# A change to a kernel

A Trainium2 kernel in raw Bass for eight cores. Each change is traced through the code before it is run; then its result is given, and at the end why.

## The inputs

From the reference program:

~~~python
D_MODEL = 1024
BATCH = 8
SEQ = 8192
DEPTH = 1
HEAD_DIM = 64
ATTN_WIDTH = D_MODEL // 2
N_Q_HEADS = ATTN_WIDTH // HEAD_DIM
N_KV_HEADS = max(1, N_Q_HEADS // 4)
Q_PER_KV = N_Q_HEADS // N_KV_HEADS
KV_WIDTH = N_KV_HEADS * HEAD_DIM
WINDOW = 128
BLOCK = 128
GMLP_WIDTH = D_MODEL - ATTN_WIDTH
GMLP_GROUPS = GMLP_WIDTH // HEAD_DIM
GMLP_GROUP_DIM = GMLP_WIDTH // GMLP_GROUPS
CHUNK = 128
MIX_WIDTH = ATTN_WIDTH + GMLP_WIDTH
D_FF = 4 * D_MODEL
IN_WIDTH = ATTN_WIDTH + 2 * KV_WIDTH + 2 * GMLP_WIDTH
SPLITS = [ATTN_WIDTH, ATTN_WIDTH + KV_WIDTH, ATTN_WIDTH + 2 * KV_WIDTH,
          ATTN_WIDTH + 2 * KV_WIDTH + GMLP_WIDTH]
ALPHA = (2.0 * DEPTH) ** 0.25
BETA = (8.0 * DEPTH) ** -0.25
LN_EPS = 1e-5
NEG_INF = -1e30
kernel_name = "hybrid_swa_sgu_deepnorm_block"
def setup_inputs(seed: int = 0) -> dict:
    key = jax.random.key(seed)
    ks = jax.random.split(key, 16)
    f32 = jnp.float32
    L = DEPTH
    x = jax.random.normal(ks[0], (BATCH, SEQ, D_MODEL), f32)
    w_in = jax.random.normal(ks[1], (L, D_MODEL, IN_WIDTH), f32) * D_MODEL ** -0.5
    w_in = w_in.at[:, :, SPLITS[1]:SPLITS[2]].multiply(BETA)
    sink = 0.5 * jax.random.normal(ks[2], (L, N_Q_HEADS), f32)
    gmlp_ln_g = 1.0 + 0.05 * jax.random.normal(ks[3], (L, GMLP_WIDTH), f32)
    gmlp_ln_b = 0.02 * jax.random.normal(ks[4], (L, GMLP_WIDTH), f32)
    w_spatial = jax.random.normal(ks[5], (L, GMLP_GROUPS, CHUNK, CHUNK), f32) * CHUNK ** -0.5
    b_spatial = 1.0 + 0.1 * jax.random.normal(ks[6], (L, GMLP_GROUPS, CHUNK), f32)
    attn_norm_g = 1.0 + 0.05 * jax.random.normal(ks[7], (L, ATTN_WIDTH), f32)
    gmlp_norm_g = 1.0 + 0.05 * jax.random.normal(ks[8], (L, GMLP_WIDTH), f32)
    w_out = jax.random.normal(ks[9], (L, MIX_WIDTH, D_MODEL), f32) * (MIX_WIDTH ** -0.5 * BETA)
    ln1_g = 1.0 + 0.05 * jax.random.normal(ks[10], (L, D_MODEL), f32)
    ln1_b = 0.02 * jax.random.normal(ks[11], (L, D_MODEL), f32)
    w_ff1 = jax.random.normal(ks[12], (L, D_MODEL, D_FF), f32) * (D_MODEL ** -0.5 * BETA)
    w_ff2 = jax.random.normal(ks[13], (L, D_FF, D_MODEL), f32) * (D_FF ** -0.5 * BETA)
    ln2_g = 1.0 + 0.05 * jax.random.normal(ks[14], (L, D_MODEL), f32)
    ln2_b = 0.02 * jax.random.normal(ks[15], (L, D_MODEL), f32)
    return {"x": x, "w_in": w_in, "sink": sink, "gmlp_ln_g": gmlp_ln_g,
            "gmlp_ln_b": gmlp_ln_b, "w_spatial": w_spatial, "b_spatial": b_spatial,
            "attn_norm_g": attn_norm_g, "gmlp_norm_g": gmlp_norm_g, "w_out": w_out,
            "ln1_g": ln1_g, "ln1_b": ln1_b, "w_ff1": w_ff1, "w_ff2": w_ff2,
            "ln2_g": ln2_g, "ln2_b": ln2_b}
~~~

## The kernel

This version passes the check below. Parts that the changes do not touch are left out, as marked.

~~~python
import numpy as np
from contextlib import ExitStack
import concourse.bass as bass
import concourse.mybir as mybir
from concourse.bass_utils import run_bass_kernel_spmd
F32 = mybir.dt.float32
BF16 = mybir.dt.bfloat16
AF = mybir.ActivationFunctionType
ALU = mybir.AluOpType
AX = mybir.AxisListType
D = 1024
NH = 8
# ... lines 13 to 16 left out
EPS_A = EPS / (ALPHA * ALPHA)
EPS_R = 512.0 * EPS
SQ512 = 512.0 ** 0.5
# ... lines 20 to 29 stand in the diff
        self.off = 0
    def tile(self, name, dtype, shape):
        n = 1
        for s in shape:
            n *= s
        words = n if dtype == F32 else (n + 1) // 2
        self.off = (self.off + 7) // 8 * 8
        t = self.nc.alloc_sbuf_tensor_at(name, [128] + list(shape), dtype, offset=BASE + 4 * self.off)
        self.off += words
        assert self.off <= WORDS, (name, self.off)
        return t.ap()
    def tiles(self, name, dtype, shape, n):
        return [self.tile(f"{name}{i}", dtype, shape) for i in range(n)]
def flat2(ap):
    return ap.rearrange("p a b -> p (a b)")
def build_nc(T=SEQ):
    NB = T // 128
# ... lines 47 to 53 stand in the diff
        return nc.dram_tensor(name, shape, F32, kind="ExternalInput").ap()
    x = din("x", [T, D])
    xt_in = din("xt", [T, D])
# ... lines 57 to 67 left out
    w_out = din("w_out", [D, D])
    ln1_g = din("ln1_g", [1, D])
    ln1_b = din("ln1_b", [1, D])
    w_ff1 = din("w_ff1", [8, 128, 4096])
    w_ff2 = din("w_ff2", [8, 128, 4096])
    ln2_g = din("ln2_g", [1, D])
    ln2_b = din("ln2_b", [1, D])
    out = nc.dram_tensor("out", [T, D], F32, kind="ExternalOutput").ap()
# ... lines 76 to 81 stand in the diff
    stats = M.tile("stats", F32, [144])
    used = [0]
    def small(n):
# ... lines 85 to 91 left out
    stB, mvB, rstdB, nmrB = smalls(12), smalls(2), smalls(1), smalls(1)
    MIX0 = M.off
    w_in_q = M.tile("w_in_q", BF16, [8, 512])
# ... lines 95 to 106 stand in the diff
    gu_sb = M.tile("gu_sb", F32, [512])
    gv_sb = M.tile("gv_sb", F32, [512])
    vn = M.tiles("vn", BF16, [512], 2)
    sgu_f = M.tile("sgu_f", F32, [512])
    sgu_n = M.tiles("sgu_n", BF16, [512], 4)
# ... lines 112 to 117 stand in the diff
    MIX1 = M.off
    G1 = M.tile("G1", F32, [D])
    B1 = M.tile("B1", F32, [D])
    X1T1 = M.off + 2048
    x1T = M.tiles("x1T", BF16, [8, 512], 2)
    rl = M.tiles("rl", F32, [512], 2)
    hst = M.tiles("hst", BF16, [1024], 3)
    W1OFF = M.off
    w1q = M.tiles("w1q", BF16, [8, 512], 8)
    M.off = W1OFF
    wi_st = M.tiles("wi_st", F32, [2048], 8)
    M.off = X1T1
    st_x = M.tiles("st_x", F32, [1024], 2)
    M.off = W1OFF + 4 * 2048
    st_4 = M.tiles("st_4", F32, [1024], 8)
    slots = st_x + st_4[6:8] + st_4[4:6]
    wo_st = slots[0:4] + st_4[0:4]
    M.off = MIX1 - 1024
    tmpA = M.tile("tmpA", F32, [384])
# ... lines 137 to 172 stand in the diff
    psum = es.enter_context(nc.psum_tensor("psum", [128, 4096], F32))
    def bank(b):
        return psum[:, b * 512:(b + 1) * 512]
    psT = bank(0).bitcast(BF16).rearrange("p (c t) -> p c t", c=8)
    psM = bank(0)
    psA, psB = bank(1), bank(2)
    psS = [bank(3), bank(4)]
    psO = bank(5)[:, 0:260]
    psH = [bank(6), bank(7)]
    def sem(name):
        return es.enter_context(nc.semaphore(name))
    def sems(name, n):
        return [sem(f"{name}_{i}") for i in range(n)]
    q_mm, kv_mm, gu_mm, gv_mm, s_mm, pv_mm, sp_mm, tr_mm, mix_mm, f_mm, y_mm = (
        sem(n) for n in ("q_mm", "kv_mm", "gu_mm", "gv_mm", "s_mm", "pv_mm", "sp_mm", "tr_mm", "mix_mm", "f_mm", "y_mm"))
    wi_act, wi_dve, wo_act, wo_dve, w1_act, w1_dve, w1_pool = (
        sem(n) for n in ("wi_act", "wi_dve", "wo_act", "wo_dve", "w1_act", "w1_dve", "w1_pool"))
    qz_a, k_ev, v_ev, gelu_u, gelu_v, exp_a, sqs_a, sqa_a, relu_a, hsq_a, mixcp_a, esink_a, y_ap, warm_a = (
        sem(n) for n in ("qz_a", "k_ev", "v_ev", "gelu_u", "gelu_v", "exp_a", "sqs_a", "sqa_a", "relu_a", "hsq_a",
                         "mixcp_a", "esink_a", "y_ap", "warm_a"))
    c_dve, idn_d, bias_t, rsum_d, lb_d = (sem(n) for n in ("c_dve", "idn_d", "bias_t", "rsum_d", "lb_d"))
    qz_d, sb_d, bn6_d, mv_d, vn_d, sg1_d, sg2_d, sg3_d, sgn_d, den_d, rec_d, attn_d, an_d = (
        sem(n) for n in ("qz_d", "sb_d", "bn6_d", "mv_d", "vn_d", "sg1_d", "sg2_d", "sg3_d", "sgn_d", "den_d", "rec_d",
# ... lines 196 to 207 stand in the diff
    yl_in = sems("yl_in", 3)
    x1s_out = sems("x1s_out", 3)
    x1h_out = sems("x1h_out", 3)
    mixT_in = sems("mixT_in", 4)
# ... lines 212 to 217 stand in the diff
    yl_out = sem("yl_out")
    slopes = [2.0 ** (-(h + 1)) for h in range(NH)]
    unit_of = {}
# ... lines 221 to 241 stand in the diff
        return 3 * m + j
    def n_exp(m, j, h):
        return 2 * (3 * m + j - 1) + h + 1
# ... lines 245 to 300 left out
    def h_half(u):
        buf, done, n = h_slot(u)
        return buf.rearrange("p (s k t) -> p s k t", s=2, k=2)[:, :, u % 2, :], done, n
    def tensor(e):
        def q_part(b, ic):
# ... lines 306 to 314 left out
            for c in range(8):
                ins = e.matmul(psA[:, ic * 128:(ic + 1) * 128], lhsT=w_in_q[:, c, ic * 128:(ic + 1) * 128],
# ... lines 317 to 319 left out
        def kv(b):
# ... lines 321 to 328 left out
            for c in range(8):
                ins = e.matmul(psB[:, 128:256], lhsT=xT[b % 3][:, c, :], rhs=w_in_kv[:, c, 128:256],
                               start=(c == 0), stop=(c == 7))
            ins.then_inc(kv_mm, 1)
        def gu(b):
# ... lines 334 to 337 left out
            for c in range(8):
                ins = e.matmul(psA, lhsT=xT[b % 3][:, c, :], rhs=w_in_gu[:, c, :], start=(c == 0), stop=(c == 7))
            ins.then_inc(gu_mm, 1)
        def gv(b):
# ... lines 342 to 345 left out
            for c in range(8):
                ins = e.matmul(psB, lhsT=xT[b % 3][:, c, :], rhs=w_in_gv[:, c, :], start=(c == 0), stop=(c == 7))
            ins.then_inc(gv_mm, 1)
        def scores(m, j):
# ... lines 350 to 357 left out
            for h in range(2):
                ins = e.matmul(psS[h], lhsT=k[64 * h:64 * h + 64, :], rhs=qz[m % 2][64 * h:64 * h + 64, :],
                               start=True, stop=True)
            ins.then_inc(s_mm, 1)
        def values(m, h):
# ... lines 363 to 365 left out
            for i in range(4):
                for j in js(m):
                    ins = e.matmul(psO[:, i * 65:i * 65 + 65], lhsT=p_slot(m, j, h)[:, i * 128:(i + 1) * 128],
                                   rhs=vaug[:, (m - 1 + j) % 6, h, 0:65], start=(j == js(m)[0]), stop=(j == js(m)[-1]))
            ins.then_inc(pv_mm, 1)
        def spatial(b):
# ... lines 372 to 378 left out
            for g in range(8):
                ins = e.matmul(psM[:, g * 64:(g + 1) * 64], lhsT=wsT[:, g, :], rhs=vn[b % 2][:, g * 64:(g + 1) * 64],
                               start=True, stop=True)
            ins.then_inc(sp_mm, 1)
        def mix_transpose(m):
# ... lines 384 to 388 left out
            for c in range(8):
                src = attn_n[m % 2][:, c * 128:(c + 1) * 128] if c < 4 else sgu_n[m % 4][:, (c - 4) * 128:(c - 3) * 128]
                ins = e.transpose(psT[:, c, :], src, ident)
            ins.then_inc(tr_mm, 1)
        def mix(m, hf):
# ... lines 394 to 410 left out
            ps = psB if hf else psA
            for c in range(8):
                ins = e.matmul(ps, lhsT=mixT[m % 2][:, c, :], rhs=w_out_bf[:, c, hf * 512:(hf + 1) * 512],
                               start=(c == 0), stop=(c == 7))
            ins.then_inc(mix_mm, 1)
        def unit(u):
            if u is None:
                return
            j, fc = divmod(u, 32)
            if fc == 0:
                e.wait_ge(x1T_in[j % 2], 64 * (j // 2 + 1))
            if j == 0 and fc % 4 == 0:
                w1_ready(e, fc // 4)
            if u >= 2:
                e.wait_ge(relu_a, u - 1)
            for c in range(8):
                ins = e.matmul(psH[u % 2], lhsT=w1q[fc // 4][:, c, (fc % 4) * 128:(fc % 4 + 1) * 128],
                               rhs=x1T[j % 2][:, c, :], start=(c == 0), stop=(c == 7))
            ins.then_inc(f_mm, 1)
# ... lines 430 to 449 left out
        for t in range(TE, STEPS):
# ... lines 451 to 480 left out
            unit(unit_of.get((t, 5)))
            unit(unit_of.get((t, 6)))
# ... lines 483 to 494 stand in the diff
            lo, hi = hT[i % 2]
            s5, s1, s2 = hS[i % 2]
# ... lines 497 to 517 stand in the diff
            e.wait_ge(hs_d, 5 * i + 3)
# ... lines 519 to 525 stand in the diff
            e.wait_ge(yadd_d, 10 * i + 6)
            product(i, 3, lo[:, :, 128:256], W11p12, onto=True)
    def scalar(e):
# ... lines 529 to 532 left out
        def relu(u):
            if u is None:
                return
            e.wait_ge(f_mm, u + 1)
            if u >= 2 and u % 2 == 0:
                e.wait_ge(hsq_d, u // 2)
            elif u >= 2:
                e.wait_ge(hsq_a, u // 2)
            e.activation(out=rl[u % 2], in_=psH[u % 2], func=AF.Relu).then_inc(relu_a, 1)
        def square(u):
            if u is None or u % 2 == 0:
                return
            dst, done, n = h_half(u)
            e.wait_ge(relu_a, u + 1)
            if n:
                e.wait_ge(done, n)
            e.activation(out=dst, in_=rl[1].rearrange("p (s t) -> p s t", s=2), func=AF.Square).then_inc(hsq_a, 1)
        def expo(m, j, h):
            if j not in js(m):
                return
            e.wait_ge(sb_d, n_exp(m, j, h))
# ... lines 554 to 594 left out
        def mix_copy(m):
# ... lines 596 to 598 left out
            e.activation(out=mixT[m % 2], in_=psT, func=AF.Copy).then_inc(mixcp_a, 1)
        def gate_squares(t):
# ... lines 601 to 605 left out
            e.activation(out=sgu_n[t % 4], in_=sgu_f, func=AF.Square, accum_out=ssq_s[t % 2]).then_inc(sqs_a, 1)
        def attn_squares(m):
            e.wait_ge(attn_d, 2 * m + 2)
# ... lines 609 to 612 left out
            e.activation(out=attn_n[m % 2], in_=attn_f, func=AF.Square, accum_out=ssq_a[m % 2]).then_inc(sqa_a, 1)
        for t in range(TE):
# ... lines 615 to 627 left out
            gate_squares(t)
            expo(t, 1, 1)
# ... lines 630 to 636 stand in the diff
                w1_cast(k)
        for t in range(TE, STEPS):
            u = [unit_of.get((t, s)) for s in range(8)]
            relu(u[0])
            square(u[0])
            relu(u[1])
            if TE < t <= NB:
# ... lines 644 to 666 left out
            relu(u[6])
            if t < NB:
                gate_squares(t)
            square(u[6])
            if t < NB:
                expo(t, 0, 1)
            if t <= NB:
# ... lines 674 to 689 stand in the diff
                if s == 1 and n < NI:
                    e.wait_ge(y_mm, 7 * (n - 1))
                    for g in range(2):
                        e.dma_start(out=flat2(hT[n % 2][g]), in_=hsc[n, :, g * 4096:(g + 1) * 4096]
                                    ).then_inc(hT_in[2 * (n % 2) + g], 16)
# ... lines 695 to 698 left out
            if 3 <= n < NI:
                e.wait_ge(y_out[n % 3], 16 * (n // 3))
                e.dma_start(out=x1r[n % 3], in_=x1s[n * 256:(n + 1) * 256, :].rearrange("(s p) d -> p s d", p=128)
                            ).then_inc(x1r_in[n % 3], 16)
        i = NI - 1
        for s in range(2):
            e.wait_ge(yl2_d, 2 * s + 2)
            e.dma_start(out=out[i * 256 + s * 128:i * 256 + (s + 1) * 128, 512:1024],
                        in_=x1r[i % 3][:, s, 512:1024]).then_inc(yl_out, 16)
    def vector(e):
        def half(u):
            if u is None or u % 2:
                return
            dst, done, n = h_half(u)
            e.wait_ge(relu_a, u + 1)
            if n:
                e.wait_ge(done, n)
            r = rl[0].rearrange("p (s t) -> p s t", s=2)
            e.tensor_tensor(out=dst, in0=r, in1=r, op=ALU.mult).then_inc(hsq_d, 1)
# ... lines 718 to 840 left out
        for t in range(TE):
# ... lines 842 to 879 left out
            if t >= 2:
                ln1_scale(m)
# ... lines 882 to 888 stand in the diff
                w1_cast(k)
        for t in range(TE, STEPS):
            u = [unit_of.get((t, s)) for s in range(8)]
# ... lines 892 to 942 left out
                gate_scale(t)
            half(u[6])
# ... lines 945 to 958 stand in the diff
            s5, s1, s2 = hS[i % 2]
            todo = ((s5, a11, a12, ALU.add), (s1, a11, a22, ALU.add), (a12, a12, a22, ALU.subtract),
                    (s2, a21, a22, ALU.add), (a21, a21, a11, ALU.subtract))
            for k in range(first, after):
                if k == 0:
# ... lines 964 to 982 stand in the diff
            place = [yo[:, 0, 0:512], yo[:, 0, 512:1024], yo[:, 1, 0:512], yo[:, 1, 512:1024]]
            seen = [0, 0, 0, 0]
            def add(n, k, c, sign):
                if seen[c]:
                    e.wait_ge(yadd_d, 10 * i + seen[c])
                seen[c] = n
                e.scalar_tensor_tensor(out=place[c], in0=bank((5 * i + k) % 8), scalar=sign / ALPHA, in1=place[c],
                                       op0=ALU.mult, op1=ALU.add).then_inc(yadd_d, 1)
            def stats(n, s, hf):
                e.wait_ge(yadd_d, 10 * i + n)
                e.bn_stats(out=stB[s][:, hf * 6:(hf + 1) * 6], in_=place[2 * s + hf]).then_inc(bnB_d, 1)
# ... lines 994 to 996 left out
            def shift(s):
# ... lines 998 to 1000 left out
                e.scalar_tensor_tensor(out=nmrB[s], in0=mvB[s][:, 0:1], scalar=-1.0, in1=rstdB[s], op0=ALU.mult,
                                       op1=ALU.mult).then_inc(nmr_d, 1)
            def apply(s):
                e.wait_ge(mvB_d, 2 * i + s + 1)
                for hf in range(2):
                    sl = slice(hf * 512, (hf + 1) * 512)
                    e.scalar_tensor_tensor(out=yo[:, s, sl], in0=yo[:, s, sl], scalar=mvB[s][:, 0:1], in1=G2[:, sl],
                                           op0=ALU.subtract, op1=ALU.mult).then_inc(yl1_d, 1)
                e.wait_ge(rB, 2 * i + s + 1)
                for hf in range(2):
                    sl = slice(hf * 512, (hf + 1) * 512)
                    e.wait_ge(yl1_d, 2 * s + hf + 1)
# ... lines 1013 to 1051 left out
    def gpsimd(e):
# ... lines 1053 to 1104 left out
        for t in range(TE, STEPS):
            if t > TE:
                ln1_root(t - 3)
                x1_half(t - 3)
            if t < NB:
                gate_root(t)
                if t + 3 < NB:
                    x_load(t + 3)
# ... lines 1113 to 1142 stand in the diff
                if i >= 1:
                    e.wait_ge(y_ap, 2 * (i - 1) + s + 1)
# ... lines 1145 to 1152 left out
                e.tensor_tensor(out=y, in0=y, in1=G2, op=ALU.mult).then_inc(g2_p, 1)
                e.wait_ge(g2_p, 2 * i + s + 1)
                e.tensor_tensor(out=y, in0=y, in1=B2, op=ALU.add).then_inc(b2_p, 1)
    def sync(e):
        def store(u):
            if u is None or u % 2 == 0:
                return
            j, fc = divmod(u, 32)
            g = fc // 2
            buf, done, _ = h_slot(u)
            e.wait_ge(hsq_a, u // 2 + 1)
            e.wait_ge(hsq_d, u // 2 + 1)
            e.dma_start(out=hsc[2 * j:2 * j + 2, :, g * 512:(g + 1) * 512].rearrange("s p n -> p s n"),
                        in_=buf.rearrange("p (s n) -> p s n", s=2)).then_inc(done, 16)
# ... lines 1167 to 1176 left out
        def y_load(m):
# ... lines 1178 to 1182 left out
            elif m >= 3:
                e.wait_ge(x1s_out[m % 3], 16 * (m // 3))
                e.wait_ge(x1h_out[m % 3], 16 * (m // 3))
            e.dma_start(out=y, in_=x[m * 128:(m + 1) * 128, :]).then_inc(yl_in[m % 3], 16)
        def x1_turn(m):
            j, s = divmod(m, 4)
            e.wait_ge(x1h_out[m % 3], 16 * (m // 3 + 1))
            if j >= 2:
                e.wait_ge(f_mm, 32 * (j - 1))
            elif j == 1:
                wait_wo_cast(e, 0)
                wait_wo_cast(e, 1)
                wait_w1_cast(e, 30)
                wait_w1_cast(e, 31)
            e.dma_start_transpose(out=x1T[j % 2][:, :, s * 128:(s + 1) * 128], in_=x1h[m * 128:(m + 1) * 128, :]
                                  ).then_inc(x1T_in[j % 2], 16)
        for i in range(7):
            _, src, h = wi_parts[i]
            e.dma_start(out=wi_st[i], in_=src[:, h * 2048:(h + 1) * 2048]).then_inc(wi_in[i], 16)
# ... lines 1202 to 1208 left out
        for c in range(8):
            if c in (4, 5):
# ... lines 1211 to 1217 stand in the diff
            e.wait_ge(y2_d, m + 1)
            e.dma_start(out=x1s[m * 128:(m + 1) * 128, :], in_=ybuf[m % 3]).then_inc(x1s_out[m % 3], 16)
# ... lines 1220 to 1223 left out
        for t in range(TE):
            if t >= 3:
                x1_turn(t - 3)
                y_load(t)
            for k in w1_group.get(t, ()):
                if k + 6 < 32:
                    w1_load(k + 6)
# ... lines 1231 to 1253 stand in the diff
                    src = sgu_n[m % 4] if k else attn_n[m % 2]
                    e.wait_ge(*((sgn_d, m + 1) if k else (an_d, m + 1)))
                    e.wait_ge(mix_mm, 2 * (m - 2) + 2)
# ... lines 1257 to 1282 stand in the diff
            e.wait_ge(b2_p, 2 * i + 2)
            e.dma_start(out=out[i * 256:(i + 1) * 256, :].rearrange("(s p) d -> p s d", p=128), in_=x1r[i % 3]
                        ).then_inc(y_out[i % 3], 16)
        i = NI - 1
        for s in range(2):
            e.wait_ge(yl2_d, 2 * s + 1)
            e.dma_start(out=out[i * 256 + s * 128:i * 256 + (s + 1) * 128, 0:512],
                        in_=x1r[i % 3][:, s, 0:512]).then_inc(yl_out, 16)
# ... lines 1291 to 1315 left out
def kernel(**inputs):
    ins = {n: np.asarray(a, dtype=np.float32) for n, a in inputs.items()}
    x = np.ascontiguousarray(ins["x"])
    B, S, _ = x.shape
# ... lines 1320 to 1347 left out
~~~

## The check

Each version is built for the chip and then run in the instruction-level simulator with its race detector on. The run must end, and the outputs must be finite and agree with the reference within bounds. A version can fail by a data race, a semaphore race, a deadlock, NaN or inf, wrong values, a read of memory that it has not written, or a refusal by the build. The simulator fills memory that was never written with NaN and refuses most reads of bytes that still belong to an earlier tile.

## Change 1, to the kernel above

~~~diff
--- before.py
+++ after.py
@@ -20,10 +20,10 @@
 BASE = 16512
 WORDS = 53200
 TE = 7
-THIN = 48
 NPE = 8
-W2_AT = 10
-W2_EVERY = 4
+LATE = 7
+SLOTS = {0: (), 1: (1,), 2: (1, 5), 3: (1, 3, 6), 4: (1, 3, 5, 7), 5: (1, 2, 4, 6, 7), 6: (0, 1, 2, 4, 6, 7),
+         7: (1, 2, 3, 4, 5, 6, 7), 8: (0, 1, 2, 3, 4, 5, 6, 7)}
 class Map:
     def __init__(self, nc):
         self.nc = nc
@@ -47,7 +47,10 @@
     NI = T // 256
     NJ = T // 512
     STEPS = NB + 3
-    NU = NJ * 32
+    NG = NJ * 3 // 16
+    G0 = NJ // 2 - NG
+    NU = 64 * G0
+    NQ = NG * 16
     nc = bass.Bass("TRN2", target_bir_lowering=False)
     es = ExitStack()
     def din(name, shape):
@@ -76,6 +79,7 @@
     x1s = nc.dram_tensor("x1s", [T, D], F32).ap()
     x1h = nc.dram_tensor("x1h", [T, D], BF16).ap()
     hsc = nc.dram_tensor("hsc", [NI, 128, 8192], BF16).ap()
+    w2x = nc.dram_tensor("w2x", [8, 128, 5, 2, 512], BF16).ap()
     es.enter_context(nc.sbuf_tensor("fence", [128, WORDS], F32))
     M = Map(nc)
     ident = M.tile("ident", BF16, [128])
@@ -95,12 +99,12 @@
     w_in_kv = M.tile("w_in_kv", BF16, [8, 256])
     w_in_gu = M.tile("w_in_gu", BF16, [8, 512])
     w_in_gv = M.tile("w_in_gv", BF16, [8, 512])
-    w_out_bf = M.tile("w_out_bf", BF16, [8, D])
+    IN1 = M.off
+    xT = M.tiles("xT", BF16, [8, 128], 3)
     wsT = M.tile("wsT", BF16, [8, 128])
     biasT = M.tile("biasT", BF16, [3, 1024])
     LG = M.tile("LG", F32, [512])
     LB = M.tile("LB", F32, [512])
-    xT = M.tiles("xT", BF16, [8, 128], 3)
     qz = M.tiles("qz", BF16, [512], 2)
     kT = M.tiles("kT", BF16, [128], 5)
     vaug = M.tile("vaug", BF16, [6, 2, 66])
@@ -112,6 +116,7 @@
     sS = M.tiles("sS", F32, [512], 2)
     pT = M.tiles("pT", BF16, [512], 6)
     attn_f = M.tile("attn_f", F32, [512])
+    w_out_bf = M.tile("w_out_bf", BF16, [8, D])
     attn_n = M.tiles("attn_n", BF16, [512], 2)
     mixT = M.tiles("mixT", BF16, [8, 128], 2)
     ybuf = M.tiles("ybuf", F32, [D], 3)
@@ -137,36 +142,55 @@
     tmpB = M.tile("tmpB", F32, [384])
     M.off = MIX1 - 2048
     wsf = M.tile("wsf", F32, [D])
-    W11, W22, W11p22, W12m22, W21m11, W11p12, W21p22 = range(7)
-    M.off = MIX0
-    w2s = M.tiles("w2s", BF16, [7, 512], 14)
-    SPARE = M.off
-    w2st = [M.tile("w2st0", F32, [2, D]), None]
-    assert M.off <= MIX1
-    M.off = MIX1
-    w2st[1] = M.tile("w2st1", F32, [2, D])
-    M.off = W1OFF
-    w2s.append(M.tile("w2s14", BF16, [7, 512]))
-    M.off = W1OFF + 2048
-    w2s.append(M.tile("w2s15", BF16, [7, 512]))
-    hT = []
-    M.off = W1OFF + 2 * 2048
-    hT.append(M.tiles("hT0", BF16, [16, 256], 2))
-    hT.append(M.tiles("hT1", BF16, [16, 256], 2))
-    x1r = [None, M.tile("x1r1", F32, [2, D]), M.tile("x1r2", F32, [2, D])]
+    assert IN1 - MIX0 == 7168
+    S1 = IN1 + 12288
+    set_off = [[X1T1 - 2048] + [MIX0 + k for k in (0, 2048, 3072, 4096)], [S1 + k for k in (0, 2048, 4096, 5120, 6144)]]
+    xS, xT124 = [], []
+    for g in range(2):
+        places = []
+        for k in range(5):
+            M.off = set_off[g][k]
+            places.append(M.tile(f"xS{g}{k}", BF16, [8, 512] if k < 2 else [4, 512]))
+        xS.append(places[:2])
+        xT124.append(places[2:])
+    M.off = IN1
+    ext = M.tiles("ext", BF16, [2, 3, 4, 128], 8)
+    M.off = S1 + 7168
+    STAGE = M.off
+    w2st = M.tiles("w2st", F32, [2, 2, 256], 2)
+    w2o = M.tiles("w2o", BF16, [5, 256], 2)
+    assert M.off <= X1T1
+    M.off = MIX0 + 5120
+    y1t = M.tile("y1t", F32, [512])
+    r11 = M.tile("r11", F32, [512])
+    u2t = M.tiles("u2t", F32, [512], 2)
+    assert M.off <= IN1
+    M.off = X1T1
+    u3 = M.tile("u3", F32, [512])
+    c21 = M.tile("c21", F32, [512])
+    hq = M.tiles("hq", BF16, [4, 2, 256], 3)
+    assert M.off <= W1OFF
+    W11, W22, W12m22, W21m11, W11p22, W21p22, W11p12 = range(7)
+    def w2s(kc, w):
+        n = 2 * w + kc % 2
+        if n < 8:
+            return flat2(w1q[kc // 2])[:, n * 512:(n + 1) * 512]
+        return ext[kc // 2].rearrange("p a b c d -> p (a b c d)")[:, (n - 8) * 512:(n - 7) * 512]
+    hT, hS = [], []
+    for z in range(2):
+        places = []
+        for k in range(5):
+            M.off = set_off[(NG + z) % 2][k]
+            places.append(M.tile(f"hT{z}{k}", BF16, [16, 256] if k < 2 else [16, 128]))
+        hT.append(places[:2])
+        hS.append(places[2:])
+    M.off = STAGE
+    x1r = [M.tile("x1r0", F32, [2, D])]
     M.off = X1T1 - 2048
-    x1r[0] = M.tile("x1r0", F32, [2, D])
-    hS = [[None] * 3, [None] * 3]
-    M.off = MIX1
-    hS[0][0] = M.tile("hS00", BF16, [16, 128])
-    hS[0][1] = M.tile("hS01", BF16, [16, 128])
-    M.off = SPARE
-    hS[0][2] = M.tile("hS02", BF16, [16, 128])
-    hS[1][0] = M.tile("hS10", BF16, [16, 128])
+    M.off = MIX0 + 5120
+    x1r.append(M.tile("x1r1", F32, [2, D]))
     M.off = X1T1
-    hS[1][1] = M.tile("hS11", BF16, [16, 128])
-    hS[1][2] = M.tile("hS12", BF16, [16, 128])
-    M.off = X1T1 + 2048
+    x1r.append(M.tile("x1r2", F32, [2, D]))
     G2 = M.tile("G2", F32, [D])
     B2 = M.tile("B2", F32, [D])
     assert M.off <= W1OFF
@@ -196,12 +220,14 @@
                          "attn_d", "an_d"))
     madd_d, bn1_d, mv1_d, y1_d, y2_d, hsq_d = (
         sem(n) for n in ("madd_d", "bn1_d", "mv1_d", "y1_d", "y2_d", "hsq_d"))
-    w2_dve, w2_act, w2_pool, hs_d = (sem(n) for n in ("w2_dve", "w2_act", "w2_pool", "hs_d"))
+    ws_d, bs_d, ud_d, hq_d, hs_d = (sem(n) for n in ("ws_d", "bs_d", "ud_d", "hq_d", "hs_d"))
+    p_mm, y1_a, rq_a, hq_a = (sem(n) for n in ("p_mm", "y1_a", "rq_a", "hq_a"))
+    w2_pool, w2x_out = sem("w2_pool"), sems("w2x_out", 2)
     yadd_d, bnB_d, mvB_d, nmr_d, yl1_d, yl2_d = (sem(n) for n in ("yadd_d", "bnB_d", "mvB_d", "nmr_d", "yl1_d", "yl2_d"))
     iota_p, r0a, r0, rsa, rs, raa, ra, r1a, r1, rBa, rB, g2_p, b2_p = (
         sem(n) for n in ("iota_p", "r0a", "r0", "rsa", "rs", "raa", "ra", "r1a", "r1", "rBa", "rB", "g2_p", "b2_p"))
     wi_in = sems("wi_in", 7)
-    wo_in = sems("wo_in", 8)
+    wo_in = sems("wo_in", 4)
     w1_in = sems("w1_in", 6)
     sk_in, small_in, ws_in, ln1_in, ln2_in = (sem(n) for n in ("sk_in", "small_in", "ws_in", "ln1_in", "ln2_in"))
     xt_in_s = sems("xt_in", 3)
@@ -212,6 +238,10 @@
     x1T_in = sems("x1T_in", 2)
     hst_out = sems("hst_out", 3)
     w2_in = sems("w2_in", 2)
+    w2r_in, w2e_in = sem("w2r_in"), sem("w2e_in")
+    w2s_in = sems("w2s_in", 4)
+    xS_in = sems("xS_in", 2)
+    hq_out = sems("hq_out", 3)
     hT_in = sems("hT_in", 4)
     x1r_in = sems("x1r_in", 3)
     y_out = sems("y_out", 3)
@@ -221,21 +251,27 @@
     step_of = {}
     u0 = 0
     for t in range(TE, STEPS):
-        for s in range(8):
-            if u0 < NU and not (s == 0 and t < TE + THIN):
-                unit_of[t, s] = u0
-                step_of[u0] = t
-                u0 += 1
-    U_TAIL = u0
-    U_LAST = NU - 32
-    w2_units = {U_TAIL + W2_AT + W2_EVERY * kc: kc for kc in range(16)}
-    assert U_TAIL + W2_AT + W2_EVERY * 15 < NU - 4
-    def wait_w2_place(e, kc):
-        if kc < 14:
-            e.wait_ge(madd_d, 2 * NB)
-            e.wait_ge(y2_d, NB)
-        else:
-            e.wait_ge(f_mm, U_LAST + 4 * (kc - 13))
+        left = STEPS - t
+        want = LATE if t >= NB else -(-(NU - 3 * LATE - u0) // (left - 3))
+        for s in SLOTS[want]:
+            unit_of[t, s] = u0
+            step_of[u0] = t
+            u0 += 1
+    assert u0 == NU
+    def a_part(p):
+        w, f = w1q[p // 2], (p % 2) * 256
+        return w[:, 0:4, f:f + 128], w[:, 4:8, f:f + 128], w[:, 0:4, f + 128:f + 256], w[:, 4:8, f + 128:f + 256]
+    def a_sums(p):
+        e3 = ext[p // 2][:, p % 2]
+        return e3[:, 0], e3[:, 1], e3[:, 2]
+    def b_part(g):
+        x1, x2 = xS[g % 2]
+        return x1[:, 0:4, :], x2[:, 0:4, :], x1[:, 4:8, :], x2[:, 4:8, :]
+    def h_quad(i, k, tk):
+        return hq[i % 3][:, 2 * tk:2 * tk + 2, k, :]
+    def hq_free(e, i):
+        if i >= 3:
+            e.wait_ge(hq_out[i % 3], 16 * (i // 3))
     def js(m):
         return [j for j in range(3) if 0 <= m - 1 + j < NB]
     def n_s(m, j):
@@ -483,12 +519,49 @@
             if 1 <= t <= NB:
                 values(t - 1, 1)
             unit(unit_of.get((t, 7)))
-        for u in range(U_TAIL, NU):
-            unit(u)
+        def quarter(i, z, lhs, rhs, onto=False):
+            for c in range(4):
+                ins = e.matmul(bank(4 * (i % 2) + z), lhsT=lhs[:, c, :], rhs=rhs[:, c, :], start=(c == 0 and not onto),
+                               stop=(c == 3), skip_group_check=onto)
+            ins.then_inc(p_mm, 1)
+        for i in range(NQ):
+            g, p = divmod(i, 16)
+            a11, a12, a21, a22 = a_part(p)
+            s1, s2, s4 = a_sums(p)
+            b11, b12, b21, b22 = b_part(g)
+            t1, t2, t4 = xT124[g % 2]
+            if p == 0:
+                e.wait_ge(xS_in[g % 2], 128 * (g // 2 + 1))
+                e.wait_ge(bs_d, 4 * (g + 1))
+            if g == 0:
+                e.wait_ge(ws_d, 4 * (p + 1))
+            if i == 0:
+                e.wait_ge(sg1_d, NB)
+                e.wait_ge(madd_d, 2 * NB)
+                e.wait_ge(sb_d, n_exp(NB - 1, js(NB - 1)[-1], 1))
+            elif i == 1:
+                e.wait_ge(attn_d, 2 * NB)
+                e.wait_ge(relu_a, NU)
+            else:
+                e.wait_ge(rq_a, 3 * (i - 2) + 1)
+            quarter(i, 0, a11, b11)
+            if i >= 2:
+                e.wait_ge(ud_d, 5 * (i - 2) + 5)
+            quarter(i, 1, s2, t2)
+            e.wait_ge(y1_a, i + 1)
+            quarter(i, 0, a12, b21, onto=True)
+            quarter(i, 2, a21, b12)
+            quarter(i, 3, s1, t1)
+            e.wait_ge(ud_d, 5 * i + 2)
+            quarter(i, 2, a22, t4, onto=True)
+            e.wait_ge(ud_d, 5 * i + 3)
+            quarter(i, 3, s4, b22, onto=True)
         def product(i, k, lhs, w, onto=False):
             ps = bank((5 * i + k) % 8)
             for kc in range(16):
-                ins = e.matmul(ps, lhsT=lhs[:, kc, :], rhs=w2s[kc][:, w, :], start=(kc == 0 and not onto),
+                if i == 0 and k == 0 and kc % 4 == 0:
+                    e.wait_ge(w2s_in[kc // 4], 32)
+                ins = e.matmul(ps, lhsT=lhs[:, kc, :], rhs=w2s(kc, w), start=(kc == 0 and not onto),
                                stop=(kc == 15), skip_group_check=onto)
             ins.then_inc(y_mm, 1)
         for i in range(NI):
@@ -497,21 +570,24 @@
             for g in range(2):
                 e.wait_ge(hT_in[2 * (i % 2) + g], 16 * (i // 2 + 1))
             if i == 0:
-                e.wait_ge(madd_d, 2 * NB)
-                e.wait_ge(w2_dve, 48)
-                e.wait_ge(w2_act, 32)
-                e.wait_ge(w2_pool, 32)
+                e.wait_ge(ud_d, 5 * (NQ - 1))
+                e.wait_ge(rq_a, 3 * (NQ - 2) + 1)
             elif i == 1:
-                e.wait_ge(relu_a, NU)
+                e.wait_ge(ud_d, 5 * NQ)
+                e.wait_ge(rq_a, 3 * NQ - 2)
             else:
                 e.wait_ge(yadd_d, 10 * (i - 2) + 7)
             product(i, 0, lo[:, :, 0:128], W12m22)
             e.wait_ge(hs_d, 5 * i + 1)
+            if i == 0:
+                e.wait_ge(w2r_in, 16 * 32)
             if i >= 2:
                 e.wait_ge(yadd_d, 10 * (i - 2) + 10)
             product(i, 1, s5, W22)
             product(i, 2, hi[:, :, 128:256], W21m11)
             e.wait_ge(hs_d, 5 * i + 2)
+            if i == 0:
+                e.wait_ge(w2e_in, 16 * 8)
             if i >= 1:
                 e.wait_ge(yadd_d, 10 * (i - 1) + 2)
             product(i, 3, s1, W11p22)
@@ -519,7 +595,10 @@
             e.wait_ge(yadd_d, 10 * i + 5)
             product(i, 2, hi[:, :, 0:128], W21p22, onto=True)
             e.wait_ge(hs_d, 5 * i + 4)
-            if i >= 1:
+            if i == 0:
+                e.wait_ge(ud_d, 5 * NQ)
+                e.wait_ge(rq_a, 3 * NQ - 2)
+            elif i >= 1:
                 e.wait_ge(yadd_d, 10 * (i - 1) + 4)
             product(i, 4, s2, W11)
             e.wait_ge(hs_d, 5 * i + 5)
@@ -630,7 +709,7 @@
             if t == 1:
                 e.wait_ge(small_in, 80)
                 for c in range(0, 8, 2):
-                    e.wait_ge(wo_in[c], 16)
+                    e.wait_ge(wo_in[c // 2], 32)
                     e.activation(out=w_out_bf[:, c, :], in_=wo_st[c], func=AF.Copy,
                                  scale=gcol[:, c:c + 1]).then_inc(wo_act, 1)
             for k in w1_group.get(t, ()):
@@ -674,16 +753,37 @@
                 attn_squares(t - 1)
             relu(u[7])
             square(u[7])
-        def w2_copies(kc):
-            e.wait_ge(w2_in[kc % 2], 32 * (kc // 2 + 1))
-            wait_w2_place(e, kc)
-            e.activation(out=w2s[kc][:, W11, :], in_=w2st[kc % 2][:, 0, 0:512], func=AF.Copy).then_inc(w2_act, 1)
-            e.activation(out=w2s[kc][:, W22, :], in_=w2st[kc % 2][:, 1, 512:1024], func=AF.Copy).then_inc(w2_act, 1)
-        for v in range(U_TAIL, NU):
-            relu(v)
-            square(v)
-            if v in w2_units:
-                w2_copies(w2_units[v])
+        for i in range(NQ):
+            b = 4 * (i % 2)
+            e.wait_ge(p_mm, 7 * i + 1)
+            if i == 0:
+                e.wait_ge(f_mm, NU)
+            else:
+                e.wait_ge(ud_d, 5 * (i - 1) + 1)
+            e.activation(out=y1t, in_=bank(b), func=AF.Copy).then_inc(y1_a, 1)
+            if i:
+                for n, buf, k, tk in ((2, c21, 1, 0), (3, u2t[(i - 1) % 2], 0, 1)):
+                    e.wait_ge(ud_d, 5 * (i - 1) + n + 2)
+                    e.activation(out=buf, in_=buf, func=AF.Relu).then_inc(rq_a, 1)
+                    e.wait_ge(rq_a, 3 * (i - 1) + n)
+                    e.activation(out=h_quad(i - 1, k, tk), in_=buf.rearrange("p (s t) -> p s t", s=2),
+                                 func=AF.Square).then_inc(hq_a, 1)
+            e.wait_ge(p_mm, 7 * i + 3)
+            e.wait_ge(hq_a, 3 * i)
+            e.activation(out=r11, in_=bank(b), func=AF.Relu).then_inc(rq_a, 1)
+            e.wait_ge(rq_a, 3 * i + 1)
+            hq_free(e, i)
+            e.activation(out=h_quad(i, 0, 0), in_=r11.rearrange("p (s t) -> p s t", s=2), func=AF.Square).then_inc(hq_a, 1)
+        i = NQ
+        for n, buf, k, tk in ((2, c21, 1, 0), (3, u2t[(i - 1) % 2], 0, 1)):
+            e.wait_ge(ud_d, 5 * (i - 1) + n + 2)
+            e.activation(out=buf, in_=buf, func=AF.Relu).then_inc(rq_a, 1)
+            e.wait_ge(rq_a, 3 * (i - 1) + n)
+            e.activation(out=h_quad(i - 1, k, tk), in_=buf.rearrange("p (s t) -> p s t", s=2),
+                         func=AF.Square).then_inc(hq_a, 1)
+        for k in range(3):
+            e.wait_ge(hst_out[k], 16 * len(range(k, NU // 2, 3)))
+            e.wait_ge(hq_out[k], 16 * len(range(k, NQ, 3)))
         for i in range(NI):
             n = i + 2
             for s in range(2):
@@ -882,7 +982,7 @@
             if t == 1:
                 e.wait_ge(small_in, 80)
                 for c in range(1, 8, 2):
-                    e.wait_ge(wo_in[c], 16)
+                    e.wait_ge(wo_in[c // 2], 32)
                     e.tensor_scalar(out=w_out_bf[:, c, :], in0=wo_st[c], scalar1=gcol[:, c:c + 1], scalar2=None,
                                     op0=ALU.mult).then_inc(wo_dve, 1)
             for k in w1_group.get(t, ()):
@@ -945,14 +1045,6 @@
             if t <= NB:
                 attn_scale(t - 1)
             half(u[7])
-        def w2_sums(kc):
-            st = w2st[kc % 2]
-            e.wait_ge(w2_in[kc % 2], 32 * (kc // 2 + 1))
-            wait_w2_place(e, kc)
-            for w, a, b, op in ((W11p22, st[:, 0, 0:512], st[:, 1, 512:1024], ALU.add),
-                                (W12m22, st[:, 0, 512:1024], st[:, 1, 512:1024], ALU.subtract),
-                                (W21m11, st[:, 1, 0:512], st[:, 0, 0:512], ALU.subtract)):
-                e.tensor_tensor(out=w2s[kc][:, w, :], in0=a, in1=b, op=op).then_inc(w2_dve, 1)
         def h_sums(i, first, after):
             lo, hi = hT[i % 2]
             a11, a21, a12, a22 = lo[:, :, 0:128], lo[:, :, 128:256], hi[:, :, 0:128], hi[:, :, 128:256]
@@ -964,19 +1056,84 @@
                     for g in range(2):
                         e.wait_ge(hT_in[2 * (i % 2) + g], 16 * (i // 2 + 1))
                     if i == 0:
-                        e.wait_ge(w2_act, 32)
-                        e.wait_ge(w2_pool, 32)
+                        e.wait_ge(p_mm, 7 * (NQ - 16))
                     elif i == 1:
-                        e.wait_ge(f_mm, NU)
+                        e.wait_ge(p_mm, 7 * NQ)
                     else:
                         e.wait_ge(y_mm, 7 * (i - 1))
                 o, a, b, op = todo[k]
                 e.tensor_tensor(out=o, in0=a, in1=b, op=op).then_inc(hs_d, 1)
-        for v in range(U_TAIL, NU):
-            half(v)
-            if v in w2_units:
-                w2_sums(w2_units[v])
-        h_sums(0, 0, 5)
+        def a_sum(p):
+            a11, a12, a21, a22 = a_part(p)
+            s1, s2, s4 = a_sums(p)
+            e.wait_ge(f_mm, NU - 32 + 2 * p + 2)
+            if p < 2:
+                e.wait_ge(gv_mm, NB)
+            else:
+                e.wait_ge(mix_mm, 2 * NB)
+            e.tensor_tensor(out=s1, in0=a21, in1=a22, op=ALU.add).then_inc(ws_d, 1)
+            e.wait_ge(ws_d, 4 * p + 1)
+            e.tensor_tensor(out=s2, in0=s1, in1=a11, op=ALU.subtract).then_inc(ws_d, 1)
+            e.tensor_tensor(out=a21, in0=a11, in1=a21, op=ALU.subtract).then_inc(ws_d, 1)
+            e.wait_ge(ws_d, 4 * p + 2)
+            e.tensor_tensor(out=s4, in0=a12, in1=s2, op=ALU.subtract).then_inc(ws_d, 1)
+        def b_sum(g, k):
+            b11, b12, b21, b22 = b_part(g)
+            t1, t2, t4 = xT124[g % 2]
+            if k == 0:
+                e.wait_ge(xS_in[g % 2], 128 * (g // 2 + 1))
+                if g == 0:
+                    e.wait_ge(gv_mm, NB)
+                elif g == 1:
+                    e.wait_ge(mix_mm, 2 * NB)
+                else:
+                    e.wait_ge(p_mm, 7 * 16 * (g - 1))
+            if k in (1, 3):
+                e.wait_ge(bs_d, 4 * g + (k + 1) // 2)
+            o, a, b = ((t1, b12, b11), (t2, b22, t1), (b12, b22, b12), (t4, b21, t2))[k]
+            e.tensor_tensor(out=o, in0=a, in1=b, op=ALU.subtract).then_inc(bs_d, 1)
+        a_sum(0)
+        for k in range(4):
+            b_sum(0, k)
+        a_sum(1)
+        for i in range(NQ):
+            g, p = divmod(i, 16)
+            b = 4 * (i % 2)
+            u2 = u2t[i % 2]
+            def add(n, z, src, dst):
+                e.scalar_tensor_tensor(out=dst, in0=bank(b + z), scalar=1.0, in1=src, op0=ALU.mult,
+                                       op1=ALU.add).then_inc(ud_d, 1)
+            e.wait_ge(p_mm, 7 * i + 2)
+            e.wait_ge(y1_a, i + 1)
+            if i >= 2:
+                e.wait_ge(hq_a, 3 * (i - 1))
+            add(1, 1, y1t, u2)
+            e.wait_ge(p_mm, 7 * i + 4)
+            e.wait_ge(ud_d, 5 * i + 1)
+            if i >= 1:
+                e.wait_ge(hq_d, i)
+            add(2, 2, u2, u3)
+            e.wait_ge(p_mm, 7 * i + 5)
+            e.wait_ge(ud_d, 5 * i + 2)
+            add(3, 3, u3, u3)
+            e.wait_ge(p_mm, 7 * i + 6)
+            if i >= 1:
+                e.wait_ge(hq_a, 3 * i - 1)
+            add(4, 2, u2, c21)
+            e.wait_ge(ud_d, 5 * i + 3)
+            hq_free(e, i)
+            r = u3.rearrange("p (s t) -> p s t", s=2)
+            e.scalar_tensor_tensor(out=h_quad(i, 1, 1), in0=r, scalar=0.0, in1=r, op0=ALU.max,
+                                   op1=ALU.mult).then_inc(hq_d, 1)
+            e.wait_ge(p_mm, 7 * i + 7)
+            e.wait_ge(ud_d, 5 * i + 4)
+            add(5, 3, u2, u2)
+            if g == 0 and p + 2 < 16:
+                a_sum(p + 2)
+            if 10 <= p < 14 and g + 1 < NG:
+                b_sum(g + 1, p - 10)
+            if i == NQ - 5:
+                h_sums(0, 0, 5)
         for i in range(NI):
             yo = x1r[i % 3]
             last = i == NI - 1
@@ -1113,30 +1270,21 @@
                 gate_rms(t)
             if t <= NB:
                 attn_rms(t - 1)
-        def w2_load(kc):
-            if kc >= 2:
-                e.wait_ge(w2_dve, 3 * (kc - 1))
-                e.wait_ge(w2_act, 2 * (kc - 1))
-                e.wait_ge(w2_pool, 2 * (kc - 1))
-            for z in range(2):
-                fc = kc + 16 * z
-                e.dma_start(out=w2st[kc % 2][:, z, :], in_=w_ff2[fc // 4][:, (fc % 4) * 1024:(fc % 4 + 1) * 1024]
-                            ).then_inc(w2_in[kc % 2], 16)
-        e.wait_ge(madd_d, 2 * NB)
-        e.wait_ge(y2_d, NB)
-        for m in range(NB - 3, NB):
-            e.wait_ge(x1s_out[m % 3], 16 * (m // 3 + 1))
-            e.wait_ge(x1h_out[m % 3], 16 * (m // 3 + 1))
-        w2_load(0)
-        w2_load(1)
+        for n in range(32):
+            st, o = w2st[n % 2], w2o[n % 2]
+            q11, q12, q21, q22 = st[:, 0, 0], st[:, 0, 1], st[:, 1, 0], st[:, 1, 1]
+            e.wait_ge(w2_in[n % 2], 32 * (n // 2 + 1))
+            if n >= 2:
+                e.wait_ge(w2x_out[n % 2], 16 * (n // 2))
+            for w, a, b, op in ((W12m22, q12, q22, ALU.subtract), (W21m11, q21, q11, ALU.subtract),
+                                (W11p22, q11, q22, ALU.add), (W21p22, q21, q22, ALU.add), (W11p12, q11, q12, ALU.add)):
+                e.tensor_tensor(out=o[:, w - 2], in0=a, in1=b, op=op).then_inc(w2_pool, 1)
         for kc in range(16):
-            st = w2st[kc % 2]
-            e.wait_ge(w2_in[kc % 2], 32 * (kc // 2 + 1))
-            wait_w2_place(e, kc)
-            for w, a, b in ((W11p12, st[:, 0, 0:512], st[:, 0, 512:1024]), (W21p22, st[:, 1, 0:512], st[:, 1, 512:1024])):
-                e.tensor_tensor(out=w2s[kc][:, w, :], in0=a, in1=b, op=ALU.add).then_inc(w2_pool, 1)
-            if kc + 2 < 16:
-                w2_load(kc + 2)
+            if kc % 2 == 0:
+                e.wait_ge(p_mm, 7 * (16 * (NG - 1) + kc + 2))
+            e.dma_start(out=w2s(kc, W11), in_=w_ff2[kc // 4][:, (kc % 4) * 1024:(kc % 4) * 1024 + 512]).then_inc(w2r_in, 16)
+            e.dma_start(out=w2s(kc, W22), in_=w_ff2[kc // 4 + 4][:, (kc % 4) * 1024 + 512:(kc % 4 + 1) * 1024]
+                        ).then_inc(w2r_in, 16)
         for i in range(NI):
             for s in range(2):
                 e.wait_ge(mvB_d, 2 * i + s + 1)
@@ -1211,7 +1359,7 @@
                 wait_wi_cast(e, 4)
             elif c in (6, 7):
                 wait_wi_cast(e, 5)
-            e.dma_start(out=wo_st[c], in_=w_out[c * 128:(c + 1) * 128, :]).then_inc(wo_in[c], 16)
+            e.dma_start(out=wo_st[c], in_=w_out[c * 128:(c + 1) * 128, :]).then_inc(wo_in[c // 2], 16)
         e.dma_start(out=G1, in_=ln1_g.partition_broadcast(128)).then_inc(ln1_in, 16)
         e.dma_start(out=B1, in_=ln1_b.partition_broadcast(128)).then_inc(ln1_in, 16)
         def x1_store(m):
@@ -1231,23 +1379,62 @@
             if t >= 2:
                 x1_store(t - 2)
         turned = TE - 3
+        def set_load(g, k):
+            m = 8 * (G0 + g) + k
+            e.wait_ge(x1h_out[m % 3], 16 * (m // 3 + 1))
+            e.dma_start_transpose(out=xS[g % 2][k // 4][:, :, (k % 4) * 128:(k % 4 + 1) * 128],
+                                  in_=x1h[m * 128:(m + 1) * 128, :]).then_inc(xS_in[g % 2], 16)
+        def w2_load(n):
+            kc, hf = divmod(n, 2)
+            if n >= 2:
+                e.wait_ge(w2_pool, 5 * (n - 1))
+            for z in range(2):
+                row = w_ff2[kc // 4 + 4 * z][:, (kc % 4) * 1024:(kc % 4 + 1) * 1024].rearrange("p (h c) -> p h c", h=2)
+                e.dma_start(out=w2st[n % 2][:, z], in_=row[:, :, hf * 256:(hf + 1) * 256]).then_inc(w2_in[n % 2], 16)
+        def w2_store(n):
+            kc, hf = divmod(n, 2)
+            e.wait_ge(w2_pool, 5 * (n + 1))
+            e.dma_start(out=w2x[kc // 2][:, :, kc % 2, hf * 256:(hf + 1) * 256], in_=w2o[n % 2]
+                        ).then_inc(w2x_out[n % 2], 16)
+        def w2_take(q):
+            e.wait_ge(p_mm, 7 * (16 * (NG - 1) + 2 * q + 2))
+            e.dma_start(out=flat2(w1q[q])[:, 4 * 512:8 * 512], in_=w2x[q, :, 0:2].rearrange("p w k c -> p (w k c)")
+                        ).then_inc(w2s_in[q // 2], 16)
+            e.dma_start(out=ext[q].rearrange("p a b c d -> p (a b c d)"),
+                        in_=w2x[q, :, 2:5].rearrange("p w k c -> p (w k c)")).then_inc(w2e_in, 16)
+        def early_set(t, s):
+            if t == NB - 1 and s < 4:
+                if s == 0:
+                    e.wait_ge(f_mm, NU - 32)
+                set_load(0, s)
+            elif t == NB and s < 4:
+                if s == 0:
+                    e.wait_ge(gv_mm, NB)
+                set_load(0, 4 + s)
         for t in range(TE, STEPS):
             u = [unit_of.get((t, s)) for s in range(8)]
-            while turned < NB and turned + 4 <= t + (t == TE) and (
+            while turned < NU // 8 and turned + 4 <= t + (t == TE) and (
                     turned < 8 or step_of.get(32 * (turned // 4 - 1) - 1, STEPS) < t):
                 x1_turn(turned)
                 turned += 1
             store(u[0])
+            early_set(t, 0)
             store(u[1])
+            early_set(t, 1)
             store(u[2])
+            early_set(t, 2)
             if t > TE:
                 x1_store(t - 3)
             store(u[3])
+            early_set(t, 3)
             store(u[4])
+            early_set(t, 4)
             store(u[5])
+            early_set(t, 5)
             if t < NB:
                 y_load(t)
             store(u[6])
+            early_set(t, 6)
             if NPE + 1 <= t <= NB:
                 m = t - 1
                 for k in range(2):
@@ -1257,26 +1444,49 @@
                     e.dma_start_transpose(out=mixT[m % 2][:, 4 * k:4 * k + 4, :], in_=src
                                           ).then_inc(mixT_in[2 * (m % 2) + k], 16)
             store(u[7])
-        for v in range(U_TAIL, NU):
-            while turned < NB and 32 * (turned // 4 - 1) <= v:
-                x1_turn(turned)
-                turned += 1
-            store(v)
-            if v == U_LAST + 4:
-                e.wait_ge(f_mm, U_LAST)
-                e.dma_start(out=x1r[0], in_=x1s[0:256, :].rearrange("(s p) d -> p s d", p=128)).then_inc(x1r_in[0], 16)
-            if v in (U_LAST + 17, U_LAST + 25):
-                i = (v - U_LAST - 17) // 8
-                e.wait_ge(f_mm, v - 1)
-                for g in range(2):
-                    e.dma_start(out=flat2(hT[i][g]), in_=hsc[i, :, g * 4096:(g + 1) * 4096]).then_inc(hT_in[2 * i + g], 16)
-            if v == U_LAST + 29:
-                e.wait_ge(f_mm, v - 1)
-                e.dma_start(out=x1r[1], in_=x1s[256:512, :].rearrange("(s p) d -> p s d", p=128)).then_inc(x1r_in[1], 16)
-        e.wait_ge(f_mm, NU)
-        e.dma_start(out=x1r[2], in_=x1s[512:768, :].rearrange("(s p) d -> p s d", p=128)).then_inc(x1r_in[2], 16)
+            early_set(t, 7)
+        def finish_mix():
+            for m in range(NB - 3, NB):
+                e.wait_ge(x1s_out[m % 3], 16 * (m // 3 + 1))
+                e.wait_ge(x1h_out[m % 3], 16 * (m // 3 + 1))
+            e.wait_ge(mix_mm, 2 * NB)
+        for i in range(NQ):
+            g, p = divmod(i, 16)
+            if i == 0:
+                finish_mix()
+                w2_load(0)
+                w2_load(1)
+            elif i <= 32:
+                w2_store(i - 1)
+                if i < 31:
+                    w2_load(i + 1)
+            if 1 <= p < 9 and g + 1 < NG:
+                if p == 1:
+                    e.wait_ge(p_mm, 7 * 16 * g)
+                set_load(g + 1, p - 1)
+            if g == NG - 1:
+                if p == 1:
+                    e.wait_ge(p_mm, 7 * 16 * g)
+                    for k in range(2):
+                        e.wait_ge(w2x_out[k], 16 * 16)
+                    for z in range(2):
+                        e.dma_start(out=flat2(hT[0][z]), in_=hsc[0, :, z * 4096:(z + 1) * 4096]).then_inc(hT_in[z], 16)
+                    e.dma_start(out=x1r[0], in_=x1s[0:256, :].rearrange("(s p) d -> p s d", p=128)).then_inc(x1r_in[0], 16)
+                if p >= 2 and p % 2 == 0:
+                    w2_take(p // 2 - 1)
+            e.wait_ge(hq_a, 3 * (i + 1))
+            e.wait_ge(hq_d, i + 1)
+            G = G0 + g
+            e.dma_start(out=hsc[4 * G:4 * G + 4, :, p * 512:(p + 1) * 512].rearrange("s p n -> p s n"),
+                        in_=hq[i % 3].rearrange("p s k t -> p s (k t)")).then_inc(hq_out[i % 3], 16)
+        w2_take(7)
+        for z in range(2):
+            e.dma_start(out=flat2(hT[1][z]), in_=hsc[1, :, z * 4096:(z + 1) * 4096]).then_inc(hT_in[2 + z], 16)
         for k in range(3):
-            e.wait_ge(hst_out[k], 16 * len(range(k, NU // 2, 3)))
+            e.wait_ge(hq_out[k], 16 * len(range(k, NQ, 3)))
+        for k in (1, 2):
+            e.dma_start(out=x1r[k], in_=x1s[k * 256:(k + 1) * 256, :].rearrange("(s p) d -> p s d", p=128)
+                        ).then_inc(x1r_in[k], 16)
         e.dma_start(out=G2, in_=ln2_g.partition_broadcast(128)).then_inc(ln2_in, 16)
         e.dma_start(out=B2, in_=ln2_b.partition_broadcast(128)).then_inc(ln2_in, 16)
         for i in range(NI - 1):
~~~

### Trace

1. Hunks in order.
- Constants: `THIN`, `W2_AT` and `W2_EVERY` go; `LATE` and `SLOTS` come.
- Counts: `NG`, `G0`, `NU`, `NQ` for the last tokens.
- DRAM `w2x`.
- SBUF map: `xT` and `w_out_bf` move; `xS`, `xT124`, `ext`, `w2st`, `w2o`, `y1t`, `r11`, `u2t`, `u3`, `c21`, `hq`, `hT`, `hS`, `x1r` are placed by offset.
- Semaphores `ws_d`, `bs_d`, `ud_d`, `hq_d`, `p_mm`, `y1_a`, `rq_a`, `hq_a`, `w2x_out`, `w2r_in`, `w2e_in`, `w2s_in`, `xS_in`, `hq_out`; `wo_in` shrinks to 4.
- Unit schedule and helpers.
- Tensor: `quarter` loop, new waits in the product loop.
- Scalar: `wo_in` waits, copy and relu/square loop.
- Vector: `a_sum`, `b_sum`, combining loop, `h_sums` waits.
- GpSimd: 32 trips of weight sums, then raw weight loads.
- Sync: set loads, weight staging, `hq` stores, final loads.

2. Counts. T = 8192 gives NB = 64, NI = 32, NJ = 16, NG = 3, G0 = 5, NU = 320, NQ = 48. Units cover j = 0..9 and groups G = 5, 6, 7 cover the last 24 token blocks. `turned < NU // 8` stops at 40, and `set_load(0, 0)` starts at m = 40. These agree.

3. Is the seven-product algebra right? `s1 = a21+a22`, `s2 = s1-a11`, `a21 <- a11-a21`, `s4 = a12-s2`; `t1 = b12-b11`, `t2 = b22-t1`, `b12 <- b22-b12`, `t4 = b21-t2`. Bank 0 gives C11. u2 = P1+P6, u3 = u2+P7+P5, c21 = u2+P7+a22·t4, and the last add gives u2+P5+P3. With the sign in `t4` all four quadrants are correct. The read of bank 2 for u3 happens at `ud_d` 5i+2, and `quarter(i, 2, a22, t4, onto=True)` waits for exactly that value. Closed.

4. Are the in-place sums ordered? `ws_d` rises s1, s2, a21, s4; s2 waits 4p+1 and s4 waits 4p+2. The weight columns of p are free at `f_mm` NU-32+2p+2, which is what `a_sum` waits for. Closed.

5. Weight layout for the last product. `w2s` puts n = 2w + kc%2; for w = 2, 3 that is 4..7, and `w2_take` writes elements 4*512 to 8*512 in order w, k, c. `ext` holds w = 4..6 as six runs of 512, which is 2*3*4*128 = 3072. `w2s_in[q // 2]` collects two DMAs, 32, as `product` waits. `w2r_in` collects 32 DMAs and `w2e_in` 8, as waited. GpSimd reads and writes SBUF only, so those operands are legal. Closed.

6. `wo_in[c // 2]` now takes two DMAs of 16, and both engines wait for 32, the full total. Closed.

7. The map, in 4-byte words counted from IN1. `assert IN1 - MIX0 == 7168` holds: 2048+1024+2048+2048. Then xT ends 1536, wsT 2048, biasT 3584, LG 4096, LB 4608, qz 5120, kT 5440, vaug 5836 (next tile at 5840), gu_sb 6352, gv_sb 6864, vn 7376, sgu_f 7888, sgu_n 8912, sS 9936, pT 11472, attn_f 11984, w_out_bf 16080, attn_n 16592, mixT 17616, ybuf 20688 = MIX1. G1 and B1 end at 22736. `X1T1 = M.off + 2048` is 24784, so `x1T[0]` occupies 22736..24784.

8. `ext` is eight tiles of 1536, 0..12288, ending at S1. `ext[0]` lies exactly on `xT`, and `a_sum` for p < 2 waits for `gv_mm` NB, the last block's u/v projection; the order of the earlier projections is in left-out lines. Set 1 is S1..S1+7168, so STAGE = 19456. Sets 0 and 1 are otherwise apart.

9. From STAGE: `w2st` is two tiles of [2,2,256] F32, 1024 words each, ending 21504. `w2o` is two tiles of [5,256] BF16, 640 words each: `w2o[0]` is 21504..22144, `w2o[1]` is 22144..22784. The line `assert M.off <= X1T1` passes, since 22784 <= 24784. Does anything live below X1T1 there? `set_off[0][0]` is `X1T1 - 2048`, that is 22736, where `xS[0][0]` sits (2048 words). The tiles share 22736..22784: 48 words, 192 bytes per partition.

10. Which elements? In `xS[0][0]`, shape [8,512], the first 96 elements are k chunk 0, tokens 0..95, part of b11. In `w2o[1]` they are elements 1184..1279: row 4, columns 160..255. Row 4 is `o[:, w - 2]` with w = W11p12 = 6, which GpSimd writes on every odd n.

11. Are the two uses apart in time? `early_set` calls `set_load(0, 0)` at t = 63 into this place, and group 0 reads it in `quarter(i, 0, a11, b11)` for i = 0..15. GpSimd at n = 1 waits only for `w2_in[1]` at 32, and for n >= 2 also for `w2x_out`. Sync issues `w2_load(1)` at i = 0, after `finish_mix` (`x1s_out`, `x1h_out`, `mix_mm` 128), none of which concerns `p_mm`. So the write of row 4 at n = 1 may run while TensorE reads b11 for i = 0, 1, 2. At n = 3, `w2_load(3)` is issued at i = 2 before the `hq_a` wait of that trip, so trip 3 and later reads are unprotected, and trips up to 15 follow in any case.

12. Could a chain from `hq_a` order it? The chain holds sync behind finished quads, so GpSimd's n-th sum comes after roughly quad n-2, yet group 0 needs b11 until quad 15. Nothing makes TensorE's reads wait on `w2_pool` either. Overlap also returns at group 2: `set_load(2, 0)` at i = 17 refills `xS[0][0]` by DMA while odd n continue to 31. `b_sum(0, 0)` reads b11 on VectorE as well, ordered against `xS_in` only. The suspicion stands.

13. Remaining places, briefly. The `hq` slots are guarded by `hq_free`; u2t by `hq_a` 3(i-1); c21 by `hq_a` 3i-1. `hT[0]` is set 1 and waits for group 1's products; `hT[1]` is set 0 and loads after `w2_take(7)`, whose wait is `p_mm` 336, all products. PSUM bank reuse waits `rq_a` 3(i-2)+1 and `ud_d` 5(i-2)+5. No second failure appears there.

14. Weighing: the 48-word overlap gives an unordered GpSimd write against TensorE reads of live activations, on every schedule. Wrong values would follow too, since b11 is overwritten while needed, but the race detector meets the unordered pair first. No build refusal is expected, because tiles are placed at explicit offsets and the printed assert passes. The forecast is a data race in SBUF.

Verdict before the run: it fails with a data race (chance of passing: 5 in 100).

### Result

The version failed with a data race.

~~~text
RaceCondition: Single-core race (core 0)
WRITE(w2o1_149) without proper synchronization with prior op READ(xS00_128) which is PE instruction #10157, but this WRITE is only synchronized with PE instructions through #10156.
Prior Instruction I-12125 :  PE Matmult out=[dt.float32@psum_set:[[4096, 128], [1, 512]]] in=[dt.bfloat16@xS00_128_set:[[4096, 128], [1, 512]], dt.bfloat16@w1q0_99_set:[[4096, 128], [1, 128]]] start_tensor_calc=True stop_tensor_calc=False tile_size=(128, 128) tile_position=(0, 0) 
Current Instruction I-31764 :  PL TensorTensor out=[dt.bfloat16@w2o1_149_set+1024:[[1280, 128], [1, 256]]] in=[dt.float32@w2st1_147_set:[[1024, 128], [1, 256]], dt.float32@w2st1_147_set+256:[[1024, 128], [1, 256]]] op=AluOpType.add  update:S[w2_pool]++1
~~~

## Trying a fix

Steps 9 to 11 found it: Pool's write of `w2o1_149` at +1024 is row 4, and PE #10157 reads `xS00_128`. A repair must move 48 words clear. Moving half of `w2st[1]` onto `hst[2]` frees 512. `hq[2]` covers `hst[0]` and `hst[1]`, likely unguarded at first use.

~~~diff
--- before.py
+++ after.py
@@ -158,7 +158,7 @@
     M.off = S1 + 7168
     STAGE = M.off
-    w2st = M.tiles("w2st", F32, [2, 2, 256], 2)
+    w2st = [M.tiles("w2st0", F32, [2, 256], 2), M.tiles("w2st1", F32, [2, 256], 1)]
     w2o = M.tiles("w2o", BF16, [5, 256], 2)
-    assert M.off <= X1T1
+    assert M.off <= X1T1 - 2048
     M.off = MIX0 + 5120
     y1t = M.tile("y1t", F32, [512])
@@ -170,4 +170,5 @@
     c21 = M.tile("c21", F32, [512])
     hq = M.tiles("hq", BF16, [4, 2, 256], 3)
+    w2st[1].append(M.tile("w2st11", F32, [2, 256]))
     assert M.off <= W1OFF
     W11, W22, W12m22, W21m11, W11p22, W21p22, W11p12 = range(7)
@@ -273,4 +274,7 @@
         if i >= 3:
             e.wait_ge(hq_out[i % 3], 16 * (i // 3))
+        elif i == 2:
+            for k in range(2):
+                e.wait_ge(hst_out[k], 16 * len(range(k, NU // 2, 3)))
     def js(m):
         return [j for j in range(3) if 0 <= m - 1 + j < NB]
@@ -1273,5 +1277,5 @@
         for n in range(32):
             st, o = w2st[n % 2], w2o[n % 2]
-            q11, q12, q21, q22 = st[:, 0, 0], st[:, 0, 1], st[:, 1, 0], st[:, 1, 1]
+            q11, q12, q21, q22 = st[0][:, 0], st[0][:, 1], st[1][:, 0], st[1][:, 1]
             e.wait_ge(w2_in[n % 2], 32 * (n // 2 + 1))
             if n >= 2:
@@ -1391,5 +1395,5 @@
             for z in range(2):
                 row = w_ff2[kc // 4 + 4 * z][:, (kc % 4) * 1024:(kc % 4 + 1) * 1024].rearrange("p (h c) -> p h c", h=2)
-                e.dma_start(out=w2st[n % 2][:, z], in_=row[:, :, hf * 256:(hf + 1) * 256]).then_inc(w2_in[n % 2], 16)
+                e.dma_start(out=w2st[n % 2][z], in_=row[:, :, hf * 256:(hf + 1) * 256]).then_inc(w2_in[n % 2], 16)
         def w2_store(n):
             kc, hf = divmod(n, 2)
@@ -1456,4 +1460,5 @@
                 finish_mix()
                 w2_load(0)
+                e.wait_ge(hst_out[2], 16 * len(range(2, NU // 2, 3)))
                 w2_load(1)
             elif i <= 32:
~~~

The stage area now ends 2816 words after `STAGE`, inside the 3280 free, and its assert guards set 0. The moved half ends exactly at `W1OFF`. Waits for the final `hst_out` totals protect `w2st11` and the first `hq[2]`; all those stores are issued earlier, so no deadlock should arise. The slot counts rest on the patch's own closing waits. A race in the later product loop, hidden so far, remains the chief risk. Chance of passing: 72 in 100.

The patched version passed the check.

The run confirms the 48-word overlap gone; `w2st`'s three halves and `w2o` end at 22272. It cures the fault, though not run on a chip. The `hst_out[2]` wait keeps `w2_load(1)` behind the last `hst[2]` stores. The closing waits that give the slot counts are change 1's, at the end of its first new loop in `scalar`, and not the patch's own. The `hst_out[0]` and `hst_out[1]` waits at i = 2 were not tested alone, and their "likely unguarded" rests on left-out slot lines.

## Why change 1 failed

The deciding rule is the code's address arithmetic: `assert M.off <= X1T1` tests the end of `xS[0][0]`, not its start. Before the change `w2st[1]` began at MIX1 and ended at 22736, exactly at `X1T1 - 2048`, so it stayed clear of the place at `X1T1 - 2048`. A chip would be harmed: the Trainium skill's page "Trainium Architecture — The Big Picture" says engines run independently, synchronised only through semaphores, and sync's `w2_store(1)` forces the overwrite before later quads read b11.

The trace in hindsight. Steps 9 to 11 decided it: offsets, overlapping row, missing `p_mm` wait. Step 12, "ordered against `xS_in` only", is false: `b_sum(0, 0)` also waits `gv_mm` NB. Its "Nothing makes TensorE's reads wait on `w2_pool` either" is false too for the later quads: `w2_store(1)` waits `w2_pool` 10 ahead of the `hq[2]` store of quad 2, `hq_free` at i = 5 waits for that store, and `y1_a` 7 carries the wait to TensorE, so its b11 reads from quad 7 on follow the overwrite. Step 13, "The `hq` slots are guarded by `hq_free`", is false for i < 3, where the helper waits for nothing. `hq[2]` is 27856..28880, exactly `hst[0]` and `hst[1]`, whose last `hsc` stores no printed wait completes before i = 2. So "No second failure appears there" is doubtful: a second race is likely, but no run showed it; the patched version adds `hst_out` waits at i = 2. Step 8 leaves the earlier projections' order to left-out lines; the pass reports no race there.

To carry over. When tiles are placed by explicit offset, compare each tile's range with the range of every tile whose uses are not ordered apart from its own, not only with the next region's bound, and check that a slot-reuse helper also covers the buffer's first use over old data.
